# Two transformer layers with several attention branches and a gated feed-forward

A Trainium2 kernel in Tile, and a series of changes to it. Each change is traced through the code, then its result is given.

The kernel runs two layers over 512 tokens of width 1024, and each float32 operand of k.mm is split into a high and a low part so that three matmuls stand for one product. A small time model, Flow, decides in which order generators write their instructions: the process of lowest rank that is due goes first, and the trunk has rank 100. prefetch walks a list of operand keys and fills ring slots as products release them. The feed-forward forms gate and up with seven block products per hidden block, and partial results are copied into PSUM banks on which later matmuls accumulate. Semaphores, slots and accesses to one buffer are ordered by dependency tracking in the order of the code, and the ready["weights"] tuple holds keys back until their raw buffers exist.

## The inputs

The reference program's inputs, by name, type and shape:

~~~text
x: float32 [1, 512, 1024]
w_in: float32 [2, 1024, 2048]
w_out: float32 [2, 1024, 1024]
lam_qk: float32 [2, 4, 32]
a_subln_g: float32 [2, 64]
b_q_norm_g: float32 [2, 64]
b_k_norm_g: float32 [2, 64]
c_ln_g: float32 [2, 256]
c_ln_b: float32 [2, 256]
c_w_s: float32 [2, 4, 128, 128]
c_b_s: float32 [2, 4, 128]
ln1_g: float32 [2, 1024]
ln1_b: float32 [2, 1024]
w_gate: float32 [2, 1024, 2816]
w_up: float32 [2, 1024, 2816]
w_down: float32 [2, 2816, 1024]
ln2_g: float32 [2, 1024]
ln2_b: float32 [2, 1024]
~~~

## The kernel

This version passes the check below. Parts that the changes do not touch are left out, as marked.

~~~python
import itertools
import math
import numpy as np
import concourse.bacc as bacc
import concourse.bass as bass
import concourse.tile as tile
from concourse import mybir
from concourse.bass_utils import run_bass_kernel_spmd
from concourse.masks import make_identity
F32 = mybir.dt.float32
F32R = mybir.dt.float32r
AF = mybir.ActivationFunctionType
ALU = mybir.AluOpType
AX = mybir.AxisListType
PSUM = bass.MemoryType.PSUM
P = 128
D = 1024
T = 512
NT = T // P
DEPTH = 2
FFN = 2816
NF = FFN // P
KD = D // P
EPS = 1e-5
ALPHA = (2 * DEPTH) ** 0.25
LAT = {"c out": 1.6, "c": 1.05, "rope_a": 2.23, "split": 3.7, "turned": 0.61, "mix": 1.69, "rope_k": 4.08, "rope_q": 16.38, "split_k": 45.7, "soft_a": 2.05, "soft_b": 2.99, "copy": 1.27, "norm_a": 4.33, "put": 0.72, "ln": 4.93}
RATE = {"rank0": 3.09, "rank1": 2.96, "rank2": 0.16, "rank3": 4.47, "rank4": 4.88, "rank5": 32.35, "rankpv": 2.01, "rankev": 0, "rankx": 0, "a": 2.42, "a1": 2.34, "b": 0.12}
KNOBS = {"pin": 0, "pool1": 2, "pool2": 0, "pool3": 0, "poolac": 0, "poolbb": 1, "da": 2, "db": 3, "t2": 1, "rsb": 1, "ntail": 6, "qm": 1, "sb": 1, "cb": 0, "actdiv": 0, "kdup": 1, "splitq": 0, "splitk": 0, "ropet": 1, "aorder": 0}
NEARLY = 6
PRODUCTS = [(j, i) for n in range(0, NEARLY, 2) for i in (1, 2) for j in (n, n + 1)]
PRODUCTS += [(j, i) for n in range(0, NF, 2) for i in (1, 7, 6, 2, 5, 4, 3) for j in (n, n + 1)
             if n >= NEARLY or i not in (1, 2)]
BBS, XBB = (6, 7, 4, 5), (4, 5)
def POOLED(key):
    if key[0] == "out":
        return KNOBS["poolbb" if key[2] >= 4 else "poolac"]
    return key[0] == "in" and key[2] > 0 and KNOBS[f"pool{key[2]}"]
def r(ap):
    return ap.bitcast(F32R)
PRI = {"conv1": 147, "conv2": 0, "conv3": 41, "convac": 16, "convbb": 42, "convgu": -17, "convdn": 101, "conv0": 0, "rope_a": -331, "rope_k": -159, "rope_q": 0, "split_a": 0, "turn_a": 44, "kev": -553, "qev": -61, "soft_a": -5, "turn_p": 12, "pv_a": 3, "norm_a": -255, "soft_b": -10, "turn_pb": 0, "pv_b": 5, "ln": -474, "turn_x": 33, "wsum": 0, "convhd": 0, "strassen": 0, "res": -402, "evac_c": 19, "mixc": 17, "tabs": 26}
MID = NF - KNOBS["ntail"]
class pri:
    tc = None
    def __init__(self, name):
        self.n = PRI[name]
    def __enter__(self):
        pri.tc.cur_priority += self.n
    def __exit__(self, *a):
        pri.tc.cur_priority -= self.n
class Flow:
    def __init__(self, nc, tc):
        self.nc, self.tc = nc, tc
        pri.tc = tc
        self.now = 0.0
        self.events = {}
        self.procs = []
    def pin(self, ins):
        if KNOBS["pin"]:
            self.tc.keep_in_program_order(ins)
    def matmul(self, out, lhs, rhs, cost, **kw):
        self.pin(self.nc.tensor.matmul(out, lhs, rhs, **kw))
        self.now += cost
    def transpose(self, out, src, ident):
        self.pin(self.nc.tensor.transpose(out, src, ident))
        self.now += 0.107
    def mark(self, name, delay=0.0):
        self.events[name] = self.now + delay
    def add(self, gen, rank):
        self.procs.append([rank, gen, self.now])
        self.procs.sort(key=lambda p: p[0])
    def start(self, p):
        t = p[2]
        return self.events.get(t, math.inf) if isinstance(t, str) else t
    def run(self):
        while self.procs:
            t = min(self.start(p) for p in self.procs)
            assert t < math.inf, [p[2] for p in self.procs]
            self.now = max(self.now, t)
            p = next(p for p in self.procs if self.start(p) <= self.now)
            try:
                w = next(p[1])
                p[2] = w if isinstance(w, str) else self.now + w
            except StopIteration:
                self.procs.remove(p)
class Trunk:
    def __init__(self, nc, tc, dram, pool, psum):
        self.nc, self.tc, self.d, self.pool = nc, tc, dram, pool
        self.flow = Flow(nc, tc)
        sb = lambda name, n: pool.tile([P, n], F32, name=name)
# ... lines 90 to 94 left out
        RING = sb("RING", self.nring * 1024)
# ... lines 96 to 102 left out
        self.banks = [psum.tile([P, T], F32, name=f"bank{i}") for i in range(8)]
# ... lines 104 to 108 left out
    def region(self, tag, name, n):
        return self.pool.tile([P, n], F32, tag=tag, name=name)
# ... lines 111 to 130 left out
    def start_mix_a(self, l):
        self.mixAC = self.region("r0", f"mixAC{l}", 4096).rearrange("p (h k t) -> p h k t", h=2, k=4)
        self.kT = self.region("kT", f"kT{l}", 2048).rearrange("p (a t) -> p a t", a=4)
        va = self.region("va", f"va{l}", 2048)
        self.V = va[:, 0:1536].rearrange("p (t d) -> p t d", t=NT)
        self.oT = va[:, 1536:2048]
    def start_q_b(self, l):
        self.qTB = self.region("qk0", f"qTB{l}", 4096).rearrange("p (h t) -> p h t", h=8)
    def start_mix_b(self, l):
        self.mixB = [self.region(t, f"mixB{t}{l}", 2048).rearrange("p (k t) -> p k t", k=4) for t in ("r1a", "r1b")]
    def start_blocks(self, l):
        r0, q = self.region("r0", f"blkr{l}", 4096), self.region("qk1q", f"blkq{l}", 2048)
        two = lambda t: [t[:, i * 1024:(i + 1) * 1024].rearrange("p (k t) -> p k t", k=4) for i in range(2)]
        at = [self.XT[:, i * 2048:(i + 1) * 2048] for i in range(4)] + [r0[:, 0:2048], r0[:, 2048:4096], q]
        self.blk = dict(zip((1, 2, 4, 5, 6, 7, 3), (two(t) for t in at)))
        raw = self.region("qk1k", f"blkraw{l}", 2048)
        self.rawA = two(raw)
    def start_sums(self, l):
        self.xsum = []
        for tag in ("kT", "va"):
            t = self.region(tag, f"xsum{tag}{l}", 2048)
            self.xsum.append([t[:, j * T:(j + 1) * T] for j in range(4)])
    def start_hidden(self, l, tags):
        for tag, n in tags:
            t = self.region(tag, f"ffn{tag}{l}", n * T)
            self.hid += [t[:, i * T:(i + 1) * T] for i in range(n)]
    def start_ffn(self, l):
        self.hid = []
        self.start_hidden(l, (("qk0", 8),))
    def start_ffn2(self, l):
        self.start_hidden(l, (("kT", 4), ("va", 4), ("r1a", 4), ("r1b", 4)))
        temps = self.hid[NF:]
        self.m7 = [t[:, 0:T // 2] for t in temps]
        self.up2 = [t[:, T // 2:T] for t in temps]
    def start_weights(self, l):
        we = self.region("we", f"ffnwe{l}", 6144)
        at = [we[:, 0:2048], we[:, 2048:4096], self.RAW, None]
        self.wraw = at
        self.wt7 = [we[:, 4096 + i * T:4096 + (i + 1) * T] for i in range(4)]
    def start_weights2(self, l):
        self.wraw[3] = self.region("qk1k", f"ffnw2{l}", 2048)
    def slots(self, tag, name, n):
        t = self.region(tag, name, n * 1024)
        return [t[:, i * 1024:(i + 1) * 1024] for i in range(n)]
    def mix(self, kk):
        if kk < 4:
            return [self.mixAC[:, i, kk] for i in range(2)]
        return [self.mixB[i][:, kk - 4] for i in range(2)]
    def mm(self, out, lhs, rhs, start, stop, **kw):
        lh, ll = r(lhs[0]), r(lhs[1])
        rh, rl = r(rhs[0]), r(rhs[1])
        cost = 0.216 * rhs[0].shape[-1] / T
        self.flow.matmul(out, lh, rh, cost, start=start, stop=False, **kw)
        self.flow.matmul(out, lh, rl, cost, start=False, stop=False, **kw)
        self.flow.matmul(out, ll, rh, cost, start=False, stop=stop, **kw)
    def put(self, dst, src, low=None):
        nc = self.nc
        nc.scalar.copy(out=r(dst[0]), in_=src)
        (low or nc.vector).tensor_tensor(out=r(dst[1]), in0=src, in1=dst[0], op=ALU.subtract)
    def load(self, src, slots, raw=None, on_pool=False):
        nc = self.nc
# ... lines 192 to 196 left out
        if on_pool == 2:
            nc.scalar.copy(out=r(hi), in_=raw)
            for e, half in ((nc.vector, slice(0, 512)), (nc.gpsimd, slice(512, 1024))):
                e.tensor_tensor(out=r(lo[:, half]), in0=raw[:, half], in1=hi[:, half], op=ALU.subtract)
        else:
            self.put([hi, lo], raw, nc.gpsimd if on_pool else nc.vector)
        return [hi, lo]
def build(nc, tc, d, ctx_pools):
    pool, psum = ctx_pools
    k = Trunk(nc, tc, d, pool, psum)
    NS = 2
    X, xT, B, st, ident = k.X, k.xT, k.banks, k.st, k.ident
    ACT, DVE, POOL, SYNC = nc.scalar, nc.vector, nc.gpsimd, nc.sync
    F = PE = k.flow
    KEEP = 64
    stp = [KEEP]
    def small(n):
        if stp[0] + n > st.shape[1]:
            stp[0] = KEEP
        a = st[:, stp[0]:stp[0] + n]
        stp[0] += n
        return a
    def rsqrt(out, src, n):
        POOL.tensor_tensor(out=out, in0=src, in1=k.mhalf[:, 0:n], op=ALU.pow)
    order = []
    for l in range(DEPTH):
# ... lines 223 to 238 left out
    free = list(k.ring)
    held = {}
    nxt = [0]
    xfree, x2free, efree, hfree, more = [], [], [], [], []
    hidden_done = set()
    raw_at, ts = {}, {}
    def raw_gu(l, j):
        key = (l, j)
        if key not in raw_at:
            t = k.wraw[j % 4]
            for a in range(2):
                SYNC.dma_start(out=t[:, a * D:(a + 1) * D], in_=d["w_gu"][l, j, a])
            raw_at[key] = [t[:, i * T:(i + 1) * T] for i in range(4)]
            ts[key] = {}
        return raw_at[key]
    def operand_gu(l, j, i):
        if j < NEARLY and i in (1, 2):
            key = (l, j, "early")
            if key not in raw_at:
                raw_at[key] = k.raw[j % 2]
                SYNC.dma_start(out=raw_at[key], in_=d["w_gu"][l, j, 0])
            return raw_at[key][:, (i - 1) * T:i * T]
        g0, g1, u0, u1 = raw_gu(l, j)
        t = ts[l, j]
        def diff(n, out, x, y):
            if n not in t:
                with pri("wsum"):
                    ins = POOL.tensor_tensor(out=out, in0=x, in1=y, op=ALU.subtract)
                    if j < 2:
                        tc.keep_in_program_order(ins)
                t[n] = out
            return t[n]
        if i in (1, 2, 3):
            return (g0, g1, u1)[i - 1]
        t7 = diff(7, k.wt7[j % 4], u1, u0)
        if i == 7:
            return t7
        t5 = diff(5, u0, u0, g0)
        if i == 5:
            return t5
        t6 = diff(6, g0, u1, t5)
        return t6 if i == 6 else diff(4, g1, g1, t6)
    def prefetch():
        while nxt[0] < len(order):
            key = order[nxt[0]]
            pool_, n = free, NS
            if key[0] == "out" and key[2] < 4:
                pool_ = xfree
            elif key[0] == "in" and key[2] == 0:
                pool_ = efree
            elif key[0] == "out" and key[2] in XBB:
                pool_ = x2free
            elif key[0] == "gu":
                n = 1
                if not (key[2] < NEARLY and key[3] in (1, 2)) and ready["weights"] < (key[1], 2 if key[2] == 3 else 1):
                    break
            elif key[0] == "hd":
                n = 1
                if (key[1], key[2]) not in hidden_done:
                    break
                if key[2] >= MID:
                    pool_ = hfree
            pools = [more, free] if key[0] in ("gu", "hd", "dn") and pool_ is free else [pool_]
            if sum(len(x) for x in pools) < n:
                break
            nxt[0] += 1
            s = []
            for x in pools:
                s += [(x.pop(0), x) for _ in range(min(n - len(s), len(x)))]
            homes = [x for _, x in s]
            s = [b for b, _ in s]
            with pri("conv" + (str(key[2]) if key[0] == "in" else ("ac" if key[2] < 4 else "bb") if key[0] == "out" else key[0])):
                if n == 1:
                    parts = [s[0][:, 0:T], s[0][:, T:2 * T]]
                    k.put(parts, operand_gu(*key[1:]) if key[0] == "gu" else k.hid[key[2]])
                    held[key] = (parts, s, homes)
                else:
                    held[key] = (k.load(src[key], s, on_pool=POOLED(key)), s, homes)
    ready = {"weights": (-1, 0)}
    def need(key):
        if key not in held:
            prefetch()
        return held[key][0]
    def done(key):
        _, s, homes = held.pop(key)
        for b, x in zip(s, homes):
            if x is free or x is more:
                x.append(b)
        prefetch()
    def residual(tb, cols, bank, scale, stats):
        xs = X[:, tb, cols]
        if scale is None:
            DVE.tensor_tensor(out=xs, in0=xs, in1=bank, op=ALU.add)
        else:
            DVE.scalar_tensor_tensor(out=xs, in0=xs, scalar=scale, in1=bank, op0=ALU.mult, op1=ALU.add)
        if stats is not None:
            DVE.bn_stats(out=stats, in_=xs)
    def layer_norm(tb, stats, parts=(slice(0, D),)):
        mv = small(2)
        DVE.bn_aggr(out=mv, in_=stats)
        ve = small(1)
        DVE.tensor_scalar_add(out=ve, in0=mv[:, 1:2], scalar1=EPS)
        rs = small(1)
        rsqrt(rs, ve, 1)
        for cols in parts:
            xs, g, b = X[:, tb, cols], k.GB[:, cols], k.GB[:, D + cols.start:D + cols.stop]
            DVE.scalar_tensor_tensor(out=xs, in0=xs, scalar=mv[:, 0:1], in1=g, op0=ALU.subtract, op1=ALU.mult)
            DVE.scalar_tensor_tensor(out=xs, in0=xs, scalar=rs, in1=b, op0=ALU.mult, op1=ALU.add)
            if len(parts) > 1:
                SYNC.dma_start(out=d["out"][tb * P:(tb + 1) * P, cols], in_=xs)
    halves = [slice(0, T), slice(T, D)]
    def load_gb(l, which):
        SYNC.dma_start(out=k.GB[:, 0:D], in_=d[f"ln{which}_g"][l:l + 1, :].broadcast_to([P, D]))
        SYNC.dma_start(out=k.GB[:, D:2 * D], in_=d[f"ln{which}_b"][l:l + 1, :].broadcast_to([P, D]))
# ... lines 353 to 370 left out
    SYNC.dma_start(out=k.tabs, in_=d["tabs"])
    prefetch()
    def transposes(out, src):
        for c in range(4):
            PE.transpose(out[:, c * P:(c + 1) * P], src(c), ident)
    def split(hi, lo, src, on_pool):
        ACT.copy(out=r(hi), in_=src)
        (POOL if on_pool else DVE).tensor_tensor(out=r(lo), in0=src, in1=hi, op=ALU.subtract)
    tb_ = ((3, 4, 5, 6), (3, 4), (3, 4, 7))[KNOBS['t2']]
    turn_banks, score_banks, prob_banks = (itertools.cycle(B[i] for i in b) for b in (tb_, ((5, 6, 7), (5, 6, 7, 2))[0], (3, 4)))
    def layer(l):
        lam_init = 0.8 - 0.6 * math.exp(-0.3 * l)
        ev = lambda *a: " ".join(str(x) for x in (l,) + a)
        G = k.GB
# ... lines 385 to 400 left out
        E, W = k.E, k.W
        lam = {}
        def lambda_sums():
            pr = small(64)
            lq4 = lamq.rearrange("p (a b c) -> p a b c", a=2, b=2)
            pv = pr.rearrange("p (a c) -> p a c", a=2)
            DVE.tensor_tensor(out=pv, in0=lq4[:, :, 0], in1=lq4[:, :, 1], op=ALU.mult)
            lam["sm"] = st[:, 8:10]
            DVE.tensor_reduce(out=lam["sm"], in_=pv, op=ALU.add, axis=AX.X)
        def lambda_exp():
            le = small(2)
            ACT.activation(out=le, in_=lam["sm"], func=AF.Exp)
            lam["nl"] = st[:, 10:11]
            DVE.scalar_tensor_tensor(out=lam["nl"], in0=le[:, 1:2], scalar=-lam_init, in1=le[:, 0:1], op0=ALU.add, op1=ALU.subtract)
            DVE.tensor_scalar_mul(out=gsub, in0=gsub, scalar1=1.0 - lam_init)
        def in_proj(p, banks, outer_tb, evac, need_x):
            keys = [("in", l, p, i) for i in range(4)]
            def w(kk):
                return [a[:, (kk % 2) * T:(kk % 2 + 1) * T] for a in need(keys[kk // 2])]
            def x_(kk, tb):
                return [a[:, kk, tb * P:(tb + 1) * P] for a in xT]
            if outer_tb:
                for tb in range(NT):
# ... lines 424 to 426 left out
                    for kk in range(KD):
                        k.mm(bk, x_(kk, tb), w(kk), kk == 0, kk == KD - 1)
                        if tb == NT - 1 and kk % 2 == 1:
                            done(keys[kk // 2])
                        if kk < KD - 1 and kk % KNOBS['qm'] == 0:
                            yield 0.0
                    evac(tb, bk)
                    yield 0.0
            else:
                for kk in range(KD):
                    for tb in range(NT):
# ... lines 438 to 441 left out
                def evacs():
                    for tb in range(NT):
                        if tb > 1:
                            yield ev("split a", tb - 2)
                        evac(tb, B[banks[tb]])
                F.add(evacs(), RATE['rankev'])
                yield 0.0
        def evac_c(tb, bk):
            with pri("evac_c"):
# ... lines 451 to 460 left out
                rsqrt(rs, ve, 1)
                DVE.scalar_tensor_tensor(out=v, in0=v, scalar=mv[:, 0:1], in1=clg, op0=ALU.subtract, op1=ALU.mult)
                DVE.scalar_tensor_tensor(out=k.vn[:, tb], in0=v, scalar=rs, in1=clb, op0=ALU.mult, op1=ALU.add)
                if tb == NT - 1:
                    F.mark(ev("c"), LAT["c"])
# ... lines 466 to 469 left out
        def take(tb):
            assert tb % 2 not in busy
            busy.add(tb % 2)
        def evac_a(tb, bk):
            with pri("rope_a"):
# ... lines 475 to 480 left out
                for h in range(2):
                    s_ = sa[:, :, h].unsqueeze(2).broadcast_to([P, 2, 8, 16])
                    DVE.tensor_tensor(out=v5(t2)[:, :, :, h], in0=v5(bk)[:, :, :, 1 - h], in1=s_, op=ALU.mult)
                POOL.tensor_tensor(out=t1, in0=t1, in1=t2, op=ALU.add)
                take(tb)
            F.mark(ev("rope a", tb), LAT["rope_a"])
        def turn_a():
            v4 = lambda t: t.rearrange("p (a m c) -> p a m c", a=2, m=8)
            for tb in range(NT):
# ... lines 490 to 493 left out
                with pri("split_a"):
                    for a, hi, lo in ((0, nq[:, :, :, 0], nq[:, :, :, 1]), (1, nk[:, :, 0], nk[:, :, 1])):
                        split(hi, lo, v4(t1)[:, a].unsqueeze(2).broadcast_to([P, 8, 2, 32]), KNOBS['splitk' if a else 'splitq'])
                F.mark(ev("split a", tb))
                busy.discard(tb % 2)
# ... lines 499 to 548 left out
        def gain_tabs(g, scale, dst_c, dst_s):
            gv = g.rearrange("p (a e c) -> p a e c", a=2, e=2)
            rg = rt[:, 0]
            rv = rg.rearrange("p (a e c) -> p a e c", a=2, e=2)
            for e in range(2):
                POOL.tensor_scalar_mul(out=rv[:, :, e], in0=gv[:, :, 1 - e], scalar1=scale)
            gs = rt[:, 1]
            POOL.tensor_scalar_mul(out=gs, in0=g, scalar1=scale)
            POOL.tensor_tensor(out=dst_c, in0=k.cosB, in1=gs.unsqueeze(1).broadcast_to([P, NT, 64]), op=ALU.mult)
            POOL.tensor_tensor(out=dst_s, in0=k.sinB, in1=rg.unsqueeze(1).broadcast_to([P, NT, 64]), op=ALU.mult)
        def evac_k(tb, bk):
            with pri("rope_k"):
                ACT.copy(out=k.V[:, tb], in_=bk[:, 0:384])
                rope_b(tb, bk[:, 384:512], 2, k.t1[tb % 2], k.t2, k.sq, tk[0][:, tb], tk[1][:, tb], small(2), True)
                take(tb)
            F.mark(ev("rope k", tb), LAT["rope_k"])
        def evac_q(tb, bk):
            with pri("rope_q"):
                rope_b(tb, bk, 8, k.t1[tb % 2], k.t2, k.sq, tq[0][:, tb], tq[1][:, tb], rsq[:, tb], False)
                take(tb)
            F.mark(ev("rope q", tb), LAT["rope_q"])
        def turn_b():
# ... lines 571 to 576 left out
            with pri("kev"):
                for j in range(2):
                    own = slice(64 * j, 64 * j + 64)
                    other = slice(64 * (1 - j), 64 * (1 - j) + 64)
                    for u in (own, other):
                        ACT.copy(out=r(k.kT[u, 2 * j]), in_=kb[own])
                        if u is own or not KNOBS["kdup"]:
                            DVE.tensor_tensor(out=r(k.kT[u, 2 * j + 1]), in0=kb[own], in1=k.kT[own, 2 * j], op=ALU.subtract)
                    if KNOBS["kdup"] == 1:
                        POOL.tensor_copy(out=r(k.kT[other, 2 * j + 1]), in_=k.kT[own, 2 * j + 1])
                    elif KNOBS["kdup"] == 2:
                        ACT.copy(out=r(k.kT[other, 2 * j + 1]), in_=k.kT[own, 2 * j + 1])
# ... lines 589 to 591 left out
            for tb in range(NT):
                yield ev("rope q", tb)
                with pri("qev"):
# ... lines 595 to 599 left out
                    for j in range(2):
                        own, other = slice(64 * j, 64 * j + 64), slice(64 * (1 - j), 64 * (1 - j) + 64)
                        ACT.copy(out=r(qv[own, :, j]), in_=tv[own])
                        DVE.tensor_tensor(out=r(qv[other, :, j]), in0=tv[own], in1=qv[own, :, j], op=ALU.subtract)
                F.mark(ev("q", tb), LAT["turned"])
            k.start_mix_b(l)
            load_gb(l, 1)
            F.mark(ev("mix b"))
        def attn_a():
# ... lines 609 to 613 left out
            for hp in range(2):
# ... lines 615 to 617 left out
                for qb in range(NT):
                    for hh in range(2):
                        e = [E[:, (2 * (i % 2) + m) * T:(2 * (i % 2) + m + 1) * T] for m in range(2)]
                        i += 1
                        with pri("soft_a"):
                            ss = [s0v[:, qb, hh:hh + 1], small(1)]
                            for m in range(2):
                                S = next(score_banks)
# ... lines 626 to 632 left out
                            DVE.scalar_tensor_tensor(out=c, in0=ss[0], scalar=lam["nl"], in1=r1, op0=ALU.mult, op1=ALU.mult)
                            DVE.scalar_tensor_tensor(out=e[0], in0=e[1], scalar=c, in1=e[0], op0=ALU.mult, op1=ALU.add)
                        t_s = F.now
                        pend.append((hp, hh, qb, e, t_s + LAT["soft_a"]))
                        if hp == 1 and qb == 0 and hh == 0:
                            F.mark(ev("scores a", 0))
                        yield RATE["a"] / 2
                        if len(pend) >= KNOBS['da']:
                            yield from turn_p(pend.pop(0))
                        yield max(0.0, t_s + RATE["a1" if hp else "a"] - F.now)
                if hp == 1 and pend:
                    yield from turn_p(pend.pop(0))
                lam[hp] = s0s
        def turn_p(job):
# ... lines 647 to 649 left out
            yield max(0.0, t - F.now)
            if hp == 1 and hh == 0 and qb == 0:
                yield ev("pv a", 0)
            with pri("turn_p"):
                tbk = next(prob_banks)
                transposes(tbk, lambda c: e[0][:, c * P:(c + 1) * P])
                ACT.copy(out=W[hh][:, :, qb * P:(qb + 1) * P], in_=tbk.rearrange("p (k q) -> p k q", k=NT))
            if hh == 1 and qb == NT - 1:
                F.mark(ev("turned a", hp), LAT["turned"])
        def out_a():
            yield ev("k")
            for hp in range(2):
# ... lines 662 to 685 left out
                me = small(8)
                DVE.tensor_scalar(out=me, in0=ms, scalar1=1.0 / 64, scalar2=EPS, op0=ALU.mult, op1=ALU.add)
                rs = small(8)
                rsqrt(rs, me, 8)
# ... lines 690 to 695 left out
                ACT.activation(out=r(hi), in_=tbk, func=AF.Copy, scale=gsub)
                DVE.scalar_tensor_tensor(out=r(lo), in0=tbk, scalar=gsub, in1=hi, op0=ALU.mult, op1=ALU.subtract)
            F.mark(ev("mix a"), LAT["put"])
        def attn_b():
            yield ev("pv a", 1)
            pend = []
            def finish(job):
                qb, j, c, p_, t = job
                yield max(0.0, t - F.now)
                with pri("turn_pb"):
# ... lines 706 to 708 left out
                    ACT.copy(out=wT[:, :, c], in_=tbk.rearrange("p (k q) -> p k q", k=NT))
                if j == 1 and c == 3:
                    if qb == 0:
                        yield ev("mix b")
                    F.add(pv_b(qb), RATE['rankpv'])
                    yield ev("pv b", qb)
            n = 0
            for qb in range(NT):
                yield ev("q", qb)
                for j in range(2):
                    for c in range(4):
                        t_s = F.now
                        with pri("soft_b"):
                            S = next(score_banks)
# ... lines 723 to 736 left out
                        pend.append((qb, j, c, p_, F.now + LAT["soft_b"]))
                        yield RATE["b"] / 2
                        if len(pend) >= KNOBS['db']:
                            yield from finish(pend.pop(0))
                        yield max(0.0, t_s + RATE["b"] - F.now)
            for job in pend:
                yield from finish(job)
        def pv_b(qb):
            yield LAT["turned"]
            with pri("pv_b"):
                pv = B[2]
                for kb in range(NT):
                    for j in (1, 0):
                        PE.matmul(pv[64 * j:64 * j + 64, :], k.V[:, kb, 256 + j * 64:256 + (j + 1) * 64], W[j][:, kb], 0.44,
                                  start=kb == 0, stop=kb == NT - 1)
                k.put([m[:, :, qb * P:(qb + 1) * P] for m in k.mixB], pv.rearrange("p (c q) -> p c q", c=4))
            F.mark(ev("pv b", qb))
            F.mark(ev("mix b", qb), LAT["put"])
        def w_out(tb, ks, scale, last, stats):
            for n in range(2):
                for kk in ks:
                    w = need(("out", l, kk))
                    k.mm(B[n], [m[:, tb * P:(tb + 1) * P] for m in k.mix(kk)], [a[:, n * T:(n + 1) * T] for a in w],
                         kk == ks[0], kk == ks[-1])
                    yield 0.0
                with pri("res"):
                    residual(tb, halves[n], B[n], scale, None if stats is None else stats[:, n])
            if last:
                for kk in ks:
                    done(("out", l, kk))
        AC, BB = (0, 1, 2, 3), BBS
        def turn_x(tb, banks, name):
            yield LAT["ln"]
            for hf in range(2):
                with pri("turn_x"):
                    transposes(banks[hf], lambda c: X[:, tb, (hf * 4 + c) * P:(hf * 4 + c + 1) * P])
                    k.put([x[:, hf * 4:hf * 4 + 4, tb * P:(tb + 1) * P] for x in xT], banks[hf].rearrange("p (c t) -> p c t", c=4))
                if hf == 0:
                    yield 0.0
            F.mark(name, LAT["put"])
        def weights():
            yield ev("pv b", NT - 1)
            k.start_weights(l)
            for j in range(2):
                raw_gu(l, j)
        def turn_xs(tb, banks, name):
            yield LAT["ln"]
            if tb == 2:
                yield ev("pv b", NT - 1)
                k.start_sums(l)
            cols = slice((tb % 2) * P, (tb % 2 + 1) * P)
            part = lambda i: [a[:, :, cols] for a in k.blk[i]]
            flat = lambda t: t.rearrange("p (c t) -> p c t", c=4)
            src = [flat(banks[hf]) for hf in range(2)]
            for hf in range(2):
                with pri("turn_x"):
                    transposes(banks[hf], lambda c: X[:, tb, (hf * 4 + c) * P:(hf * 4 + c + 1) * P])
                    if tb < 2:
                        ACT.copy(out=k.rawA[hf][:, :, cols], in_=src[hf])
                        k.put(part(1 + hf), src[hf])
                if hf == 0:
                    yield 0.0
            if tb >= 2:
                with pri("turn_x"):
                    r22, s1, s2, s3 = (flat(t) for t in k.xsum[tb - 2])
                    a11, a12 = (k.rawA[i][:, :, cols] for i in range(2))
                    DVE.tensor_tensor(out=s3, in0=a11, in1=src[0], op=ALU.subtract)
                    ACT.copy(out=r22, in_=src[1])
                    k.put(part(7), s3)
                    DVE.tensor_tensor(out=s1, in0=src[0], in1=r22, op=ALU.add)
                    DVE.tensor_tensor(out=s2, in0=s1, in1=a11, op=ALU.subtract)
                    k.put(part(6), s2)
                    k.put(part(5), s1)
                    k.put(part(4), src[1])
                    DVE.tensor_tensor(out=r22, in0=a12, in1=s2, op=ALU.subtract)
                    k.put(part(3), r22)
            F.mark(name, LAT["put"])
        HT = slice(0, T // 2), slice(T // 2, T)
        def product(j, i, bank, start):
            w = need(("gu", l, j, i))
            for kk in range(4):
                k.mm(bank[:, HT[0]], [q[:, kk * P:(kk + 1) * P] for q in w], [x[:, kk] for x in k.blk[i]],
                     start and kk == 0, kk == 3, skip_group_check=True)
                if kk < 3:
                    yield 0.0
            done(("gu", l, j, i))
        def gates(j, i, bank, bk):
            h1, h2 = (k.hid[j][:, c] for c in HT)
            p, q, v = (B[b][:, HT[0]] for b in bk)
            m7, up2 = (k.m7[j % 2], k.up2[j % 2]) if i in (7, 5, 4) else (None, None)
            with pri("strassen"):
                if i == 1:
                    if j < NEARLY:
                        ACT.copy(out=h2, in_=p)
                    else:
                        ACT.copy(out=q, in_=p)
                elif i == 2:
                    ACT.activation(out=h1, in_=p, func=AF.Silu)
                elif i == 7:
                    ACT.copy(out=m7, in_=v)
                    if j < NEARLY:
                        DVE.tensor_copy(out=q, in_=h2)
                elif i == 6:
                    ACT.copy(out=v, in_=q)
                elif i == 5:
                    DVE.tensor_tensor(out=up2, in0=v, in1=m7, op=ALU.add)
                elif i == 4:
                    DVE.tensor_tensor(out=h2, in0=q, in1=m7, op=ALU.add)
                    ACT.activation(out=h2, in_=h2, func=AF.Silu)
                    POOL.tensor_tensor(out=h2, in0=h2, in1=up2, op=ALU.mult)
                elif i == 3:
                    DVE.tensor_tensor(out=h1, in0=h1, in1=v, op=ALU.mult)
                    hidden_done.add((l, j))
        def gate_up():
            k.start_ffn(l)
            got = 0
            for j, i in PRODUCTS:
                while got < 4 and not (j < NEARLY and i in (1, 2) and got >= 2):
                    yield ev("y", got)
                    got += 1
                    if got == 4:
                        k.start_ffn2(l)
                        k.start_weights2(l)
                        ready["weights"] = (l, 2)
                        prefetch()
                if j < NEARLY and i in (1, 2):
                    p = (5, 6)[j % 2]
                else:
                    p = ((5, 6), (2, 7))[j // 2 % 2][j % 2]
                bk = (p, (0, 1)[j % 2], (3, 4)[j % 2])
                bank = B[bk[{1: 0, 2: 0, 6: 1, 4: 1, 7: 2, 5: 2, 3: 2}[i]]]
                yield from product(j, i, bank, i in (1, 7))
                gates(j, i, bank, bk)
                yield 0.0
            for tag in ("qk1q", "qk1k"):
                more.extend(k.slots(tag, f"slot{tag}{l}", 2))
            hfree.extend(k.slots("we", f"slotw{l}", 6))
            prefetch()
        def down(j, tb, cols, bank, first=0, last=NF - 1):
            w = need(("dn", l, j))
            hp = [a[:, tb * P:(tb + 1) * P] for a in need(("hd", l, j))]
            k.mm(bank, hp, [a[:, cols] for a in w], j == first, j == last)
        def ffn():
            yield from gate_up()
            dbank = [(2, 7), (5, 6), (0, 1), (3, 4)]
            mid = MID
            for j in range(mid):
                for tb in range(NT):
                    for n in range(2):
                        cut = l == DEPTH - 1 and tb == NT - 1 and n == 1
                        down(j, tb, halves[n], B[dbank[tb][n]], 0, mid - 1 if cut else NF - 1)
                done(("hd", l, j))
                done(("dn", l, j))
                yield 0.0
            for tb in range(NT):
                parts = list(halves)
                end = l == DEPTH - 1 and tb == NT - 1
                if end:
                    residual(tb, halves[1], B[dbank[tb][1]], ALPHA, None)
                    parts[1:] = [slice(T, T + 256), slice(T + 256, D)]
                stats = small(18)[:, 0:6 * len(parts)].rearrange("p (a c) -> p a c", c=6)
                for i, cols in enumerate(parts):
                    cut = end and i > 0
                    bank = B[dbank[0][i - 1]][:, 0:256] if cut else B[dbank[tb][i]]
                    for j in range(mid, NF):
                        down(j, tb, cols, bank, mid if cut else 0)
                        yield 0.0
                    with pri("ln"):
                        residual(tb, cols, bank, None if cut else ALPHA, stats[:, i])
                if tb == NT - 1:
                    for j in range(mid, NF):
                        done(("dn", l, j))
                        held.pop(("hd", l, j))
                    more.clear()
                    hfree.clear()
                with pri("ln"):
                    layer_norm(tb, stats, *([parts] if end else []))
                if l == DEPTH - 1:
                    if not end:
                        SYNC.dma_start(out=d["out"][tb * P:(tb + 1) * P, :], in_=X[:, tb])
                else:
                    F.add(turn_x(tb, [B[dbank[tb][0]], B[dbank[tb][1]]], f"{l + 1} x {tb}"), 0)
        def main():
            yield from in_proj(1, [0, 1, 2, 7], l > 0, evac_a, l > 0)
            if l == 0:
                for tb in range(NT):
                    SYNC.dma_start(out=X[:, tb], in_=d["x"][tb * P:(tb + 1) * P, :])
            yield from in_proj(0, [[5, 6], [5, 6, 7], [0, 1]][KNOBS['cb']], True, evac_c, False)
            F.mark(ev("p0 done"))
            yield from in_proj(2, [0, 1], True, evac_k, False)
            yield from in_proj(3, [0, 1], True, evac_q, False)
            xfree.extend(k.XT[:, i * 1024:(i + 1) * 1024] for i in range(8))
            prefetch()
            yield ev("mix a")
            for tb in range(NT):
                yield from w_out(tb, AC, ALPHA, tb == NT - 1, None)
            x2free.extend(k.XT[:, i * 1024:(i + 1) * 1024] for i in range(4, 8))
            prefetch()
            k.start_blocks(l)
            F.add(weights(), 0)
            for tb in range(NT):
                yield ev("mix b", tb)
                stats = small(12).rearrange("p (a c) -> p a c", a=2)
                yield from w_out(tb, BB, None, tb == NT - 1, stats)
                with pri("ln"):
                    layer_norm(tb, stats)
                if tb == NT - 1:
                    load_gb(l, 2)
                    ready["weights"] = (l, 1)
                    prefetch()
                F.add(turn_xs(tb, [B[2], B[7]] if tb == 3 else [B[3], B[4]], ev("y", tb)), RATE['rankx'])
            yield from ffn()
        return main, [turn_a, turn_b, attn_a, out_a, attn_b, mix_c]
    def trunk():
        for l in range(DEPTH):
            if l > 0:
                k.start_layer(l)
                efree.extend(k.early)
                prefetch()
            main, others = layer(l)
            for i, g in enumerate(others):
                F.add(g(), RATE[f'rank{i}'])
            yield from main()
    F.add(trunk(), 100)
    F.run()
def rope_tables():
    def cs(pos, dim):
        inv = (1.0 / (np.float32(10000.0) ** (np.arange(0, dim, 2, dtype=np.float32) / np.float32(dim)))).astype(np.float32)
        ang = pos.astype(np.float32)[:, None] * inv[None, :]
        ang = np.concatenate([ang, ang], axis=-1)
        sgn = np.concatenate([-np.ones(dim // 2, np.float32), np.ones(dim // 2, np.float32)])
        return np.cos(ang).astype(np.float32), (np.sin(ang) * sgn).astype(np.float32)
    t = np.arange(T)
    ca, sa = cs(t, 32)
    cr, sr = cs(t // 64, 32)
    cc, sc = cs(t % 64, 32)
    s = np.float32(32 ** -0.5)
    tabs = [np.concatenate([ca * s, ca], 1), np.concatenate([sa * s, sa], 1),
# ... lines 975 to 977 left out
def lay_out(i):
    c = np.ascontiguousarray
    x = np.asarray(i["x"])[0]
    L = DEPTH
# ... lines 982 to 1000 left out
def kernel(**inputs):
    arrays = lay_out(inputs)
    nc = bacc.Bacc("TRN2", target_bir_lowering=False, num_devices=1)
    d = {n: nc.dram_tensor(n, a.shape, mybir.dt.from_np(a.dtype), kind="ExternalInput").ap() for n, a in arrays.items()}
    d["out"] = nc.dram_tensor("out", (T, D), F32, kind="ExternalOutput").ap()
    with tile.TileContext(nc) as tc:
        with tc.tile_pool(name="sb", bufs=1) as pool, tc.tile_pool(name="ps", bufs=1, space=PSUM) as psum:
            build(nc, tc, d, (pool, psum))
    res = run_bass_kernel_spmd(nc, [arrays], core_ids=[0])
    return res.results[0]["out"].reshape(1, T, D)
~~~

## The check

Each version is built for the chip and then run in the instruction-level simulator with its race detector on. The run must end, and the outputs must be finite and agree with the reference within bounds. A version can fail by a data race (a PSUM bank conflict among them), a semaphore race, a deadlock, NaN or inf, wrong values, a read of memory that it has not written, or a refusal by the build. The simulator fills memory that was never written with NaN and refuses most reads of bytes that still belong to an earlier tile. Tile gives a tile its slot at its first write; tiles of one tag take their slots in the order in which the code first writes them, while other ready work may be reordered; a deadlock over slots is found when the kernel is built.

## Change 1, to the kernel above

~~~diff
--- before.py
+++ after.py
@@ -26,7 +26,8 @@
 LAT = {"c out": 1.6, "c": 1.05, "rope_a": 2.23, "split": 3.7, "turned": 0.61, "mix": 1.69, "rope_k": 4.08, "rope_q": 16.38, "split_k": 45.7, "soft_a": 2.05, "soft_b": 2.99, "copy": 1.27, "norm_a": 4.33, "put": 0.72, "ln": 4.93}
 RATE = {"rank0": 3.09, "rank1": 2.96, "rank2": 0.16, "rank3": 4.47, "rank4": 4.88, "rank5": 32.35, "rankpv": 2.01, "rankev": 0, "rankx": 0, "a": 2.42, "a1": 2.34, "b": 0.12}
 KNOBS = {"pin": 0, "pool1": 2, "pool2": 0, "pool3": 0, "poolac": 0, "poolbb": 1, "da": 2, "db": 3, "t2": 1, "rsb": 1, "ntail": 6, "qm": 1, "sb": 1, "cb": 0, "actdiv": 0, "kdup": 1, "splitq": 0, "splitk": 0, "ropet": 1, "aorder": 0}
-NEARLY = 6
+NEARLY = 4
+SUMS_ON_DVE = ()
 PRODUCTS = [(j, i) for n in range(0, NEARLY, 2) for i in (1, 2) for j in (n, n + 1)]
 PRODUCTS += [(j, i) for n in range(0, NF, 2) for i in (1, 7, 6, 2, 5, 4, 3) for j in (n, n + 1)
              if n >= NEARLY or i not in (1, 2)]
@@ -777,8 +778,8 @@
         def weights():
             yield ev("pv b", NT - 1)
             k.start_weights(l)
-            for j in range(2):
-                raw_gu(l, j)
+            ready["weights"] = (l, 0)
+            prefetch()
         def turn_xs(tb, banks, name):
             yield LAT["ln"]
             if tb == 2:
~~~

The change lowers NEARLY to four and makes weights() set ready["weights"] to (l, 0) and call prefetch in place of calling raw_gu for two blocks. Two things are to be checked: whether (l, 0) is always set before main sets (l, 1), and whether the later raw_gu loads into k.wraw and the sums kept in program order can be scheduled without a deadlock over slots.

weights() yields `ev("pv b", NT - 1)`, calls start_weights and sets (l, 0). pv_b marks that event and also marks "mix b" 3 with a delay of 0.72. main waits for the second one, runs w_out for tb = 3 and only then sets (l, 1). weights() has rank 0 against the trunk's 100, and Flow.run takes the first due process in rank order. So (l, 0) comes first in each layer and never lowers (l, 1).

The test still asks for 1 or 2, so at (l, 0) prefetch reaches no raw_gu. From (l, 1) on, operand_gu writes each load ahead of the sums that read it. Blocks 0 and 1 make the first write of ffnwe, behind pv_b's last reads of W. Block 3 needs (l, 2): gate_up has then waited for y 0 to 3, so the last read of blkraw, the earlier tile of "qk1k", is already written when ffnw2 is first written. keep_in_program_order, by its name, holds the sums of blocks 0 and 1 to the order of the code. The slot and data waits above also point back to earlier code, so no circle closes.

Verdict: it passes the check.

Result: the version passed the check.

## Change 2, on top of change 1

~~~diff
--- before.py
+++ after.py
@@ -264,9 +264,7 @@
         def diff(n, out, x, y):
             if n not in t:
                 with pri("wsum"):
-                    ins = POOL.tensor_tensor(out=out, in0=x, in1=y, op=ALU.subtract)
-                    if j < 2:
-                        tc.keep_in_program_order(ins)
+                    (DVE if n in SUMS_ON_DVE else POOL).tensor_tensor(out=out, in0=x, in1=y, op=ALU.subtract)
                 t[n] = out
             return t[n]
         if i in (1, 2, 3):
@@ -291,7 +289,7 @@
                 pool_ = x2free
             elif key[0] == "gu":
                 n = 1
-                if not (key[2] < NEARLY and key[3] in (1, 2)) and ready["weights"] < (key[1], 2 if key[2] == 3 else 1):
+                if not (key[2] < NEARLY and key[3] in (1, 2)) and ready["weights"] < (key[1], int(key[2] % 4 == 3)):
                     break
             elif key[0] == "hd":
                 n = 1
@@ -943,9 +941,7 @@
                     layer_norm(tb, stats)
                 if tb == NT - 1:
                     load_gb(l, 2)
-                    ready["weights"] = (l, 1)
-                    prefetch()
-                F.add(turn_xs(tb, [B[2], B[7]] if tb == 3 else [B[3], B[4]], ev("y", tb)), RATE['rankx'])
+                F.add(turn_xs(tb, [B[3], B[4]], ev("y", tb)), RATE['rankx'])
             yield from ffn()
         return main, [turn_a, turn_b, attn_a, out_a, attn_b, mix_c]
     def trunk():
~~~

The change lets sums be reordered, admits "gu" keys from (l, 0) unless j % 4 is 3, removes main's ready["weights"] update, and moves the last turn_xs to B[3] and B[4]. Two things are to be checked: whether each key using k.wraw[3] waits for start_weights2, and whether the earlier raw_gu loads and sums touch only buffers whose previous readers are ordered ahead of them.

ready["weights"] takes the values (-1, 0), (l, 0) from weights() and (l, 2) from gate_up, the line after `k.start_weights2(l)`. The test asks for (l, 1) where `key[2] % 4 == 3`, and raw_gu sends exactly those blocks to k.wraw[3]. (l, 0) is below that, and so is (0, 2) against (1, 1). Keys (3, 1) and (3, 2) skip the test but read k.raw. Every user of k.wraw[3] waits.

weights() calls start_weights before it sets (l, 0), behind "pv b" 3. Blocks 0 and 1 and all of wt7 lie in ffnwe, and block 2 in RAW; loads into them wait for the tracked readers written earlier. Among the sums, t5 overwrites u0 after t7 read it, t6 reads t5 and overwrites g0, and the sum for 4 reads t6, so operands order them.

The turn_xs for tb = 2 is due before the last one, which main adds a w_out later, and at rank 0 it runs to its end first. The last turn_xs uses B[3] and B[4] before "y" 3, which gate_up awaits before product 7; that product enters those banks with start True. B[0] and B[1] keep the written-bits of w_out, which product 6 needs.

Verdict: it passes the check.

Result: the version passed the check.

## Change 3, on top of change 2

~~~diff
--- before.py
+++ after.py
@@ -856,10 +856,10 @@
                     if got == 4:
                         k.start_ffn2(l)
                         k.start_weights2(l)
-                        ready["weights"] = (l, 2)
+                        ready["weights"] = (l, 1)
                         prefetch()
                 if j < NEARLY and i in (1, 2):
-                    p = (5, 6)[j % 2]
+                    p = (5, 6, 2, 7)[j]
                 else:
                     p = ((5, 6), (2, 7))[j // 2 % 2][j % 2]
                 bk = (p, (0, 1)[j % 2], (3, 4)[j % 2])
@@ -941,7 +941,7 @@
                     layer_norm(tb, stats)
                 if tb == NT - 1:
                     load_gb(l, 2)
-                F.add(turn_xs(tb, [B[3], B[4]], ev("y", tb)), RATE['rankx'])
+                F.add(turn_xs(tb, [B[0], B[1]] if tb == 3 else [B[3], B[4]], ev("y", tb)), RATE['rankx'])
             yield from ffn()
         return main, [turn_a, turn_b, attn_a, out_a, attn_b, mix_c]
     def trunk():
~~~

The change gives early blocks two and three banks 2 and 7, moves the last turn_xs to B[0] and B[1], and has gate_up set ready["weights"] to (l, 1). Two things are to be checked: whether the written-bits of B[0] and B[1] are set where product 6 accumulates onto the copied q, and whether nothing else writes B[2] or B[7] between products 1 and 2.

w_out leaves the written-bits of all 512 columns of B[0] and B[1] set, and the last turn_xs now transposes into both banks afterwards. `transposes` writes four blocks of 128 columns per bank. The Trainium skill, "PSUM — Partial Sum Buffer", describes four such transposes as all carrying the flag that first clears the whole bank's bits. After c = 3 only columns 384 to 511 are marked; HT[0], columns 0 to 255, is clear.

For j = 0 and 1, `DVE.tensor_copy(out=q, in_=h2)` puts product 1 into those columns, and a VectorE write sets no bit. Product 6 gets start False, as only 1 and 7 start, so its first matmul finds clear bits and overwrites. q loses product 1, and `ACT.copy(out=v, in_=q)` passes the loss to v. Products 5, 4 and 3 add onto these sums, so both token halves of hidden blocks 0 and 1 are wrong.

B[2] and B[7] take only (2, 1), (3, 1), (2, 2) and (3, 2) in that span, so their sums hold. The error in q reaches the output of each layer.

Verdict: it gives wrong values.

Result: the version gave wrong values.

~~~text
output 0 (1, 512, 1024): relative error 1.471e-01 (under 2e-2 is asked for); farthest at (0, 79, 172): 0.7412500381469727 for -0.06153271347284317
~~~
